# A change to a kernel

A Trainium2 kernel in raw Bass. Each change is traced through the code before it is run; then its result is given, and at the end why.

## The inputs

From the reference program:

~~~python
D_MODEL = 1024
BATCH = 1
SEQ = 512
DEPTH = 2
CHUNK = 64
Q_BLOCK = 128
D_MIX = D_MODEL
N_GROUPS = 4
GROUP_WIDTH = D_MIX // N_GROUPS
HEAD_DIM = 64
GROUP_HEADS = GROUP_WIDTH // HEAD_DIM
MLA_Q_LORA = D_MODEL // 4
MLA_KV_LORA = D_MODEL // 8
MLA_NOPE = HEAD_DIM
MLA_ROPE = HEAD_DIM // 2
MLA_V = HEAD_DIM
ROPE_BASE = 10000.0
DIFF_QK = HEAD_DIM // 2
IDX_HEADS = 8
IDX_DIM = 32
TOPK_MAX = 256
CONV_WIDTH = 3
NUM_BUCKETS = 32
MAX_DISTANCE = 128
N_BIAS_HEADS = 2 * GROUP_HEADS + GROUP_HEADS
NORM_EPS = 1e-6
NEG = -1e30
IN_COLS = sum(w for _, w in IN_SPLITS)
DEPTH_2 = 1
MIX_WIDTH = D_MODEL
N_HEADS = MIX_WIDTH // HEAD_DIM
N_HEADS_B = N_HEADS // 4
N_HEADS_A = N_HEADS - N_HEADS_B
WIDTH_A = N_HEADS_A * HEAD_DIM
WIDTH_B = N_HEADS_B * HEAD_DIM
DILATED_PATTERNS = ((128, 1), (512, 4), (2048, 16))
DIL_BLOCK = 128
MOBA_BLOCK = 256
MOBA_TOPK = 3
MOBA_QCHUNK = 64
N_MEM = 256
CROSS_HEADS = 4
CROSS_HEAD_DIM = D_MODEL // CROSS_HEADS
REL_BUCKETS = 32
def setup_inputs(seed=0):
    out = dict(first_inputs(seed))
    for name, value in second_inputs(seed + 1).items():
        if name != "x":
            out[name + "_2"] = value
    return out
def setup_inputs(seed=0):
    import zlib
    import numpy as np
    out = dict(_drawn_inputs(seed))
    spreads = {}
    factors = {'mla_qa_g': 8.0,
     'mla_kva_g': 7.48,
     'g_out_b_2': 3.321,
     'g_cross_2': 8.0,
     'g_mem_2': 8.0,
     'g_ffn2_2': 3.751}
    for name, (base, spread) in spreads.items():
        noise = np.random.default_rng([zlib.crc32(name.encode()), seed]).standard_normal(out[name].shape)
        drawn = base * np.exp(spread * noise) if base else spread * noise
        out[name] = __import__('jax').numpy.asarray(drawn.astype(out[name].dtype))
    for name, factor in factors.items():
        out[name] = (out[name] * factor).astype(out[name].dtype)
    return out
~~~

## The kernel

This version passes the check below. Parts that the changes do not touch are left out, as marked.

~~~python
from contextlib import ExitStack
import numpy as np
import concourse.bass as bass
from concourse import mybir
P = 128
S = 512
D = 1024
KC = D // P
NT = S // P
NQB = S // P
DEPTH = 2
CHUNK = 64
# ... lines 13 to 15 left out
MEM = 256
# ... lines 17 to 49 left out
J_QIDX, J_KIDX, J_KROPE, J_WIDX, J_CQ, J_CKV, J_BQ = 0, 2, 3, 4, 5, 7, 8
J_VT, J_VN = (16, 17, 19, 21), (18, 20, 22, 23)
J_GAB, J_UQ, J_UK, J_UV, J_GCD, J_D, J_SUBLN, J_OUT = 24, 28, 32, 34, 36, 40, 46, 50
# ... lines 53 to 55 left out
PREP = {SLOT_JOB[i - 2]: [i] for i in list(range(2, 23)) + list(range(28, LAYER_SLOTS + 2))}
PREP[J_GAB + 3], PREP[J_UV + 1] = [26], [27]
FFN_JOBS = 2 * FC + KC
FFN1_JOB = PRE_JOBS + DEPTH * LAYER_JOBS
MIX_FILL = {}
for _p in range(KC - 1):
# ... lines 62 to 73 stand in the diff
SUM_CHUNK = 4
FILL = {2 + 4 * n: j for n, j in enumerate(list(range(J_GCD, J_GCD + 4)) + list(range(J_D, J_D + 6)))}
SUB_SQ, SUB_SUM, SUB_MEAN, SUB_DIAG, SUB_SPREAD, SUB_OUT = 54, 55, 57, 59, 61, 63
Y_ORDER = (0, 1, 6, 7, 4, 2, 3, 5)
Y_STEP = dict(zip(Y_ORDER, (44, 45, 46, 47, 61, 65, 66, 70)))
LAST_STEP = LAYER_SM + LOOK + 5
R_NORM, R_LATENT, R_SUBLN, LAYER_ROOTS = 0, 1, 2, 3
R_FIRST, R_FFN1, R_MIX, R_MEM, R_HEADS, R_CROSS, R_FFN2, R_FINAL = range(DEPTH * LAYER_ROOTS, DEPTH * LAYER_ROOTS + 8)
N_FIRST, N_FFN1, N_MIX, N_CROSS, N_FFN2, N_FINAL = range(DEPTH, DEPTH + 6)
H_OF = {N_FIRST: 2, N_MIX: 3, N_CROSS: 4, N_FFN2: 5}
SM2, GR2, PR2 = DEPTH * LAYER_SM, DEPTH * LAYER_GR, DEPTH * LAYER_PAIRS
def split_no(n):
    if n < FFN1_AT:
        return n // LAYER_SLOTS * LAYER_SPLIT + n % LAYER_SLOTS - sum(n % LAYER_SLOTS > r for r in RAW)
    return n - DEPTH * len(RAW) - min(max(n - KV_AT, 0), 2 * KC)
# ... lines 89 to 100 left out
def unit2(a):
    return (a // 8, *PAIR_UNITS[a % 8])
# ... lines 103 to 111 left out
def build(nc, x, wstream, params, gains, tab1, tab2, hot1, hot2, rope, ident_in, mem, lines1, lines2, out):
    ctx = ExitStack()
    with ctx:
# ... lines 115 to 121 left out
        def sem(name):
            return ctx.enter_context(nc.semaphore(name))
        def bank(name):
            return ctx.enter_context(nc.psum_tensor(name, [P, S], F32))
        proj = [bank("proj0"), bank("proj1")]
        score = [bank("score0"), bank("score1")]
        turned = [bank("turned0"), bank("turned1")]
# ... lines 129 to 135 left out
        yT = sb("yT", [P, KC, S])
# ... lines 137 to 147 left out
        sq = prob
# ... lines 149 to 156 left out
        arena = sb("arena", [P, ARENA])
# ... lines 158 to 166 left out
        bias1 = view(N_B1 + 1, S)
        qidxT, kidxT, widx = view(2, S), view(S), view(NT, 8)
        qA, kA, krope = view(4, S), view(4, S), view(2, S)
        ropes = view(2, S)
        cqn, ckvn = qidxT, kidxT
        bqT, bkT, cqT, ckT = view(2, S), view(2, S), view(2, S), view(2, S)
        vA, vBC = view(NT, 4 * HD), view(NT, 8 * HD)
        dBC = view(4, S)
        dB, dC = dBC[:, 0:2, :], dBC[:, 2:4, :]
        dU = tmp
        index = view(NQB - 1, S)
        relu = dBC
        cbias = view(4, S)
# ... lines 180 to 186 left out
        xnat = view(NT, D)
        linebuf, hotbuf, tabbuf = view(2, FW), view(2, FW), view(2, 16)
        at[0] = 0
        bias2 = view(N_B2 + 1, S)
        qT2, kT2, v2 = view(2, S), view(2, S), view(2, S)
        vT2 = tanh
# ... lines 193 to 198 stand in the diff
        assert ARENA - 2 * FC * S >= B2_EARLY * S
        inner_hi = over("inner_hi", "arena", [P, FC, S], ARENA - 2 * FC * S)
        inner_lo = over("inner_lo", "arena", [P, FC, S], ARENA - FC * S)
        wload = [sem(f"wload{s}") for s in range(RING)]
        hi_ready = sem("hi_ready")
        lo_ready, pool_lo_ready = sem("lo_ready"), sem("pool_lo_ready")
        part_done = sem("part_done")
        x_loaded, consts_loaded, par_loaded = sem("x_loaded"), sem("consts_loaded"), sem("par_loaded")
        tab_loaded = [sem("tab1_loaded"), sem("tab2_loaded")]
        ones_set, line_saved = sem("ones_set"), sem("line_saved")
        bias1_loaded, bias2_loaded, mem_loaded = sem("bias1_loaded"), sem("bias2_loaded"), sem("mem_loaded")
        bias1_masked, zero2_set, gain2_ready = sem("bias1_masked"), sem("zero2_set"), sem("gain2_ready")
        job_done = sem("job_done")
        job_free = [sem("job_free0"), sem("job_free1")]
        sq_ready, sq_added, sum_done = sem("sq_ready"), sem("sq_added"), sem("sum_done")
        mean_ready, root_ready = sem("mean_ready"), sem("root_ready")
        spread_ready, spread_done = sem("spread_ready"), sem("spread_done")
        R_ready, R2_ready, x1_ready = sem("R_ready"), sem("R2_ready"), sem("x1_ready")
        hh_ready, h_ready = sem("hh_ready"), sem("h_ready")
        idx_done = sem("idx_done")
        relu_ready, idx_added = sem("relu_ready"), sem("idx_added")
        topk_step = sem("topk_step")
        mask_ready, cbias_ready = sem("mask_ready"), sem("cbias_ready")
        krope_moved, krope_step, kA_ready = sem("krope_moved"), sem("krope_step"), sem("kA_ready")
        latsq_ready, latsum_done, latent_ready = sem("latsq_ready"), sem("latsum_done"), sem("latent_ready")
        rope_step, qA_ready = sem("rope_step"), sem("qA_ready")
        tanh_ready, gate_ready = sem("tanh_ready"), sem("gate_ready")
        lam_step, lam_exp, lam_ready = sem("lam_step"), sem("lam_exp"), sem("lam_ready")
        conv_step = sem("conv_step")
        score_done = sem("score_done")
        min_ready, exp_ready = sem("min_ready"), sem("exp_ready")
        rrow_ready, diag_ready = sem("rrow_ready"), sem("diag_ready")
        turn_done, turn_out, pv_done = sem("turn_done"), sem("turn_out"), sem("pv_done")
        o_free = [sem("o_free0"), sem("o_free1")]
        oBsq_ready, y_done = sem("oBsq_ready"), sem("y_done")
# ... lines 234 to 240 stand in the diff
        ENDS = {g[0]: n for n, g in enumerate(GROUPS)}
        cbias_users = [a for a, u in enumerate(UNITS) if u[0] == "C" and u[2]]
        GATE_JOB = list(range(J_GAB, J_GAB + 4)) + list(range(J_GCD, J_GCD + 4))
        SPREAD_NO = {r: 2 * DEPTH + n for n, r in enumerate((R_FIRST, R_FFN1, R_MIX, R_HEADS, R_CROSS, R_FFN2))}
        spread = [tmp[:, :, :].rearrange("p a b -> p (a b)").rearrange("p (a b) -> p a b", b=P),
                  tanh[:, :, :].rearrange("p a b -> p (a b)").rearrange("p (a b) -> p a b", b=P)]
# ... lines 247 to 252 left out
        def wait_out(eng, L, *jobs):
            for j in jobs:
                eng.wait_ge(job_free[bank_of(j)], uses(L, j) + 1)
        def wait_out2(eng, *jobs):
            for j in jobs:
                eng.wait_ge(job_free[j % 2], j // 2 + 1)
        def slot_used(eng, n):
# ... lines 260 to 276 left out
            eng.wait_ge(job_done, MIX_JOB[what] + 1)
# ... lines 278 to 281 left out
        def _(sp):
# ... lines 283 to 285 left out
            sp.wait_ge(x_loaded, 16 * NT)
# ... lines 287 to 293 left out
            for h in range(N_B1):
                sp.dma_start(bias1[:, h, :], bass.AP(lines1.tensor, h * FW, [[1, P], [1, S]])).then_inc(bias1_loaded, 16)
            sp.dma_start(ropes[HD:HD + 32, :, :], rope).then_inc(bias1_loaded, 16)
            def load(n, s):
                src = wstream[n] if isinstance(n, int) else wstream[bass.ds(n, 1)].rearrange("a p n -> p (a n)")
                sp.dma_start(ring[:, s, :], src).then_inc(wload[s], 16)
# ... lines 300 to 314 left out
            def load_bias2(heads):
                for h in heads:
                    sp.dma_start(bias2[:, h, :], bass.AP(lines2.tensor, h * FW, [[1, P], [1, S]])).then_inc(bias2_loaded, 16)
# ... lines 318 to 321 left out
            sp.dma_start(memnat, mem.rearrange("(t p) d -> p t d", p=P)).then_inc(mem_loaded, 16)
# ... lines 323 to 325 left out
        def _(pool):
# ... lines 327 to 340 left out
            def add_squares(n):
                for c in range(1, KC - 1):
                    pool.wait_ge(sq_ready, n * KC + (c + 1))
                    if c > 1:
                        pool.wait_ge(sq_added, n * (KC - 2) + (c - 1))
                    pool.tensor_tensor(sq[:, 3, :], sq[:, 0, :] if c == 1 else sq[:, 3, :], sq[:, c % 3, :], ALU.add)\
                        .then_inc(sq_added, 1)
# ... lines 348 to 356 left out
            with pool.Fori(0, DEPTH) as L:
# ... lines 358 to 368 left out
                root(2 * NT)
# ... lines 370 to 373 left out
                for n, a in enumerate(cbias_users):
                    branch, pair, qb, h, m = UNITS[a]
                    if a > SUB_DIAG + 1 >= cbias_users[n - 1]:
                        wait_out(pool, L, J_SUBLN, J_SUBLN + 1)
                        root(4 * NT)
                    if n >= 4:
                        pool.wait_ge(min_ready, L * LAYER_SM + (cbias_users[n - 4] + 1))
                    pool.tensor_tensor(cbias[:, n % 4, 0:width(qb)], index[:, qb - 1, 0:width(qb)],
                                       rising(bias1[:, 8 + 2 * pair + h, :], width(qb)), ALU.add).then_inc(cbias_ready, 1)
                add_squares(L + 1)
                norm_root(L * 2 + 2)
            add_squares(N_FFN1)
            norm_root(SPREAD_NO[R_FFN1])
            add_squares(N_MIX)
            norm_root(SPREAD_NO[R_MIX])
            pool.wait_ge(job_done, FFN1_JOB + FFN_JOBS)
            pool.memset(bias2[:, N_B2, :], 0.0).then_inc(zero2_set, 1)
            for a in sorted(MIX_FILL):
                what, n = MIX_FILL[a]
                if what == "MSUM":
                    wait_out2(pool, MIX_JOB["MSUM", 0])
                    root(MEM // P)
# ... lines 396 to 401 stand in the diff
            norm_root(SPREAD_NO[R_CROSS])
            add_squares(N_FFN2)
            norm_root(SPREAD_NO[R_FFN2])
            add_squares(N_FINAL)
            norm_root(len(SPREAD_NO) + 2 * DEPTH)
        @block.tensor
        def _(pe):
            for n, heads in enumerate((N_B1, N_B2)):
                pe.wait_ge(tab_loaded[n], 32)
                for half in range(2):
                    j = BIAS_JOB + 2 * n + half
                    if j >= 2:
                        pe.wait_ge(job_free[j % 2], j // 2)
                    pe.matmul(proj[j % 2][0:heads, 0:FW // 2], tabbuf[0:34, n, 0:heads],
# ... lines 416 to 418 left out
            pe.wait_ge(x_loaded, 16 * NT)
            for c in range(KC):
                j = XT_JOB + c
                pe.wait_ge(job_free[j % 2], j // 2)
                for t in range(NT):
                    mm = pe.transpose(proj[j % 2][:, t * P:(t + 1) * P], xnat[:, t, c * P:(c + 1) * P], ident[:, :])
                mm.then_inc(job_done, 1)
            pe.wait_ge(ones_set, 5)
            def add_squares(to, col, chunk, first=False, blocks=NT, weights=None):
                w = ones[:, 0:1] if weights is None else weights
                n = w.shape[1]
                for t in range(blocks):
                    mm = pe.matmul(to[:, col + n * t:col + n * (t + 1)], chunk[:, t * P:(t + 1) * P], w,
                                   start=(first and t == 0), stop=False, skip_group_check=True)
                return mm
            def norm_sum(n):
# ... lines 435 to 437 left out
                add_squares(turned[0], 0, sq_last).then_inc(sum_done, 1)
            def spread_roots(to, factors, rows=P, row0=0, blocks=NT):
                for t in range(blocks):
                    mm = pe.matmul(to[row0:row0 + rows, t * P:(t + 1) * P], ones[:, 0:rows], factors[:, t, :],
                                   start=True, stop=True)
                return mm
            def norm_spread(r):
                pe.wait_ge(spread_ready, r + 1)
                spread_roots(turned[1], spread[0]).then_inc(spread_done, 1)
# ... lines 447 to 457 left out
            def attend(units, groups, emit_scores, emit_turn, emit_pv, fill):
                ends = {g[0]: n for n, g in enumerate(groups)}
                late = None
                for a in range(len(units) + LOOK + 1):
                    if a < len(units):
                        emit_scores(a)
                    if a - LOOK in ends:
                        emit_turn(ends[a - LOOK])
# ... lines 466 to 473 stand in the diff
                    pe.wait_ge(job_free[bank_of(j)], uses(L, j))
                def parts_ready(i):
                    if on_pool(i):
                        pe.wait_ge(pool_lo_ready, L * POOL_LOWS + (low_no(i) + 1))
                    else:
# ... lines 479 to 483 left out
                def in_job(j, first=False):
# ... lines 485 to 487 left out
                    products(proj[bank_of(j)][:, :], i % RING, i % 2, range(KC), hhi, hlo, chunk_of,
# ... lines 489 to 493 left out
                norm_spread(L * LAYER_ROOTS + R_NORM)
# ... lines 495 to 499 left out
                for t in range(NT):
# ... lines 501 to 531 left out
                spread_roots(turned[0], spread[0][:, NT:2 * NT, :]).then_inc(spread_done, 1)
# ... lines 533 to 589 left out
                def pv(g):
                    branch, pair, qb, h, m = UNITS[GROUPS[g][0]]
                    o = 2 * "ABC".index(branch) + pair
                    if o >= 2 and qb == 0 and h == 0:
                        pe.wait_ge(o_free[o % 2], L * 3 + (o // 2))
# ... lines 595 to 602 left out
                def fill(a):
                    if a in FILL:
                        in_job(FILL[a])
                    if a == SUB_SUM:
                        for pair in range(2):
                            j = J_SUBLN + pair
                            bank_free(j)
                            pe.wait_ge(oBsq_ready, L * 2 + (pair + 1))
                            add_squares(proj[bank_of(j)], 0, oBsq[:, pair, :], True, weights=halves[:, :]).then_inc(job_done, 1)
                    if a == SUB_SPREAD:
                        pe.wait_ge(spread_ready, L * LAYER_ROOTS + (R_SUBLN + 1))
                        for pair in range(2):
                            j = J_SUBLN + 2 + pair
                            bank_free(j)
                            for h in range(2):
                                mm = spread_roots(proj[bank_of(j)], spread[pair][:, NT * h:NT * (h + 1), :], HD, h * HD)
                            mm.then_inc(job_done, 1)
# ... lines 620 to 627 left out
            def bank2(j):
                pe.wait_ge(job_free[j % 2], j // 2)
# ... lines 630 to 640 left out
            def ffn(j0, n0, norm, r):
                s0 = low_no(n0)
                def up_jobs(i, first=()):
                    for s in range(4):
                        j = j0 + s
                        pe.wait_ge(job_free[j % 2], i * 2 + j // 2)
                        pe.wait_ge(lo_ready, i * 4 + (s0 + s + 1))
                        products(proj[j % 2][:, :], s, s % 2, range(KC), hhi, hlo, chunk_of,
# ... lines 649 to 651 left out
                def second_norm():
                    norm_sum(N_FFN1)
                    norm_spread(R_FFN1)
                up_jobs(0, (lambda: norm_spread(r), second_norm) if r == R_FIRST else (lambda: norm_spread(r),))
# ... lines 656 to 658 left out
                with pe.Fori(0, 2) as i:
                    for c in range(4):
                        j = j1 + c
                        pe.wait_ge(job_free[j % 2], i * 2 + j // 2)
                        for u in range(3):
                            s = 3 * c + u
                            pe.wait_ge(lo_ready, i * 12 + (s1 + s + 1))
                            blocks = range(8 * u, min(8 * u + 8, FC))
                            if c == 0:
                                pe.wait_ge(inner_ready, (r != R_FIRST) * FC + blocks[-1] + 1)
                            products(proj[j % 2][:, :], s % RING, s % 2, blocks, inner_hi, inner_lo, chunk_of,
                                     first=(u == 0), last=(u == 2)).then_inc(job_done if u == 2 else part_done, 1)
# ... lines 671 to 676 stand in the diff
                    return
                b = bank2(j)
                if what == "VN":
                    wait_out2(pe, MIX_JOB["VT", n])
                    for t in range(NT):
                        mm = pe.transpose(b[:, t * P:(t + 1) * P], vT2[:, n % 2, t * P:(t + 1) * P], ident[:, :])
                elif what == "MT":
                    pe.wait_ge(mem_loaded, 16)
                    for t in range(2):
                        mm = pe.transpose(b[:, t * P:(t + 1) * P], memnat[:, t, n * P:(n + 1) * P], ident[:, :])
                elif what == "MSUM":
                    pe.wait_ge(memsq_ready, KC)
                    for c in range(KC):
                        mm = add_squares(b, 0, memsq[:, c, :], c == 0, MEM // P)
                elif what == "MROOT":
                    pe.wait_ge(spread_ready, R_MEM + 1)
                    mm = spread_roots(b, spread[0], blocks=MEM // P)
                mm.then_inc(job_done, 1)
            def scores2(a):
                pair, qb, h = unit2(a)
                if a % 8 == 0:
                    wait_out2(pe, MIX_JOB["K", pair], MIX_JOB["VN", pair])
# ... lines 699 to 702 left out
            def turn2(g, kbs):
                pe.wait_ge(turn_out, GR2 + g - 1)
                pe.wait_ge(diag_ready, SM2 + g + 1)
                for kb in range(kbs):
                    mm = pe.matmul(turned[g % 2][:, kb * P:(kb + 1) * P], prob[:, g % 4, kb * P:(kb + 1) * P],
                                   diag[:, g % 4, :], start=True, stop=True)
                mm.then_inc(turn_done, 1)
            def pv2(g):
                pair, qb, h = unit2(g)
                if g % 8 == 0:
                    pe.wait_ge(o_free[pair % 2], (PR2 + pair) // 2)
                pe.wait_ge(turn_out, GR2 + g + 1)
                for kb in range(qb + 1):
                    at_v = kb * P + h * HD
# ... lines 717 to 733 stand in the diff
                if n == 0:
                    wait_out2(pe, MIX_JOB["MROOT", 0])
                    pe.wait_ge(memN_ready, KC - 1)
                at = KV_AT + n
                pe.wait_ge(wload[at % RING], 16 * (at // RING + 1))
                w = ring[:, at % RING, :]
                if n < KC:
                    for k in range(KC):
                        mm = pe.matmul(b[:, 0:MEM], w[:, k * P:(k + 1) * P], memN[:, k, :], start=(k == 0), stop=(k == KC - 1))
                else:
                    for t in range(2):
                        for k in range(KC):
# ... lines 746 to 757 stand in the diff
                    job2(MIX_JOB[what, c], at + c, hhi, ylo, (lambda k: pe.wait_ge(y_ready, y0 + k + 1)) if c == 0 else None)
            out_jobs("OUT", MIXOUT_AT, KC * DEPTH)
            for c in range(KC):
                job2(MIX_JOB["CQ", c], CQ_AT + c, hhi, hlo, h_there(N_CROSS) if c == 0 else None)
                if c == 0:
                    norm_spread(R_CROSS)
            wait_out2(pe, MIX_JOB["CQ", KC - 2], MIX_JOB["CQ", KC - 1])
            def scores3(a):
# ... lines 766 to 768 left out
                for i in range(2):
                    mm = pe.matmul(score[a % 2][:, 0:MEM], cqT2[:, 2 * h + i, qb * P:(qb + 1) * P], ckT2[:, 2 * h + i, :],
                                   start=(i == 0), stop=(i == 1))
                mm.then_inc(score_done, 1)
            def pv3(g):
                h, qb = g // 4, g % 4
                pe.wait_ge(turn_out, GR2 + 64 + g + 1)
                for i in range(2):
                    if qb == 0:
                        pe.wait_ge(o_free[i], (PR2 + 8) // 2 + h)
                    for kb in range(2):
                        mm = pe.matmul(opsum[i][:, qb * P:(qb + 1) * P], cv2[:, kb, (2 * h + i) * P:(2 * h + i + 1) * P],
                                       pT[:, g % 2, kb * P:(kb + 1) * P], start=(kb == 0), stop=(kb == 1))
                mm.then_inc(pv_done, 1)
            attend(range(16), [(a, [a]) for a in range(16)], scores3, lambda g: turn2(64 + g, 2), pv3, lambda a: None)
            out_jobs("CO", CO_AT, KC * (DEPTH + 1))
# ... lines 785 to 796 left out
        def _(act):
# ... lines 798 to 802 left out
            for n, heads in enumerate((N_B1, N_B2)):
                for half in range(2):
                    j = BIAS_JOB + 2 * n + half
                    act.wait_ge(job_done, j + 1)
                    act.activation(linebuf[0:heads, n, half * (FW // 2):(half + 1) * (FW // 2)],
                                   proj[j % 2][0:heads, 0:FW // 2], ACT.Copy, scale=-1.0).then_inc(job_free[j % 2], 1)
            def square(n, c):
                if 3 <= c < KC - 1:
                    act.wait_ge(sq_added, n * (KC - 2) + max(1, c - 3))
                act.activation(sq[:, c % 3, :] if c < KC - 1 else sq_last, xT[:, c, :], ACT.Square).then_inc(sq_ready, 1)
            def high(src, dst, ready, scale=1.0):
                act.activation(rounded(dst), src, ACT.Copy, scale=scale).then_inc(ready, 1)
# ... lines 815 to 832 left out
            def copy_R(spreads):
                act.wait_ge(spread_done, spreads)
                act.activation(R[:, :], turned[1][:, :], ACT.Copy).then_inc(R_ready, 1)
# ... lines 836 to 839 left out
            def copy_turned(g, W, turns, pvs):
# ... lines 841 to 843 left out
                act.activation(pT[:, g, 0:W], turned[g][:, 0:W], ACT.Copy).then_inc(turn_out, 1)
# ... lines 845 to 850 left out
            with act.Fori(0, DEPTH) as L:
# ... lines 852 to 854 left out
                def copy(j, dst, scale=1.0, cols=S):
                    src = take(j)
                    act.activation(dst, src[:, 0:cols], ACT.Copy, scale=scale).then_inc(job_free[bank_of(j)], 1)
# ... lines 858 to 870 left out
                act.activation(krope[HD:HD + 32, 1, :], krope[HD + 32:P, 1, :], ACT.Copy).then_inc(krope_moved, 1)
# ... lines 872 to 879 left out
                for n in range(3):
                    wait_out(act, L, J_CQ + n)
                    act.activation(sq[:, n, :], cqn[:, n, :] if n < 2 else ckvn, ACT.Square).then_inc(latsq_ready, 1)
# ... lines 883 to 885 left out
                for j in range(J_VT[0], J_GAB):
                    if j in J_VT:
                        prepare_after(j)
                    else:
                        n = J_VN.index(j)
                        src = take(j)
                        act.activation(vBC[:, :, n * P:(n + 1) * P], src[:, :].rearrange("p (t c) -> p t c", c=P), ACT.Copy)\
                            .then_inc(job_free[bank_of(j)], 1)
                def gate(n):
# ... lines 895 to 897 left out
                    act.activation(tanh[:, n % 2, :], yT[:, n, :], ACT.Tanh, scale=0.5).then_inc(tanh_ready, 1)
# ... lines 899 to 904 left out
                for h in range(4):
                    src = take(J_UQ + h)
                    act.activation(qA[0:96, h, :], src[0:96, :], ACT.Copy, scale=-(96 ** -0.5))
                    act.activation(swq[HD:HD + 32, h, :], src[96:P, :], ACT.Copy, scale=-(96 ** -0.5)).then_inc(job_free[bank_of(J_UQ + h)], 1)
                for pair in range(2):
                    src = take(J_UK + pair)
                    act.activation(kA[0:HD, 2 * pair, :], src[0:HD, :], ACT.Copy)
                    act.activation(kA[0:HD, 2 * pair + 1, :], src[HD:P, :], ACT.Copy).then_inc(job_free[bank_of(J_UK + pair)], 1)
                for half in range(2):
                    src = take(J_UV + half)
                    act.activation(vA[:, 2 * half:2 * half + 2, :], src[:, :].rearrange("p (t c) -> p t c", c=256), ACT.Copy)\
                        .then_inc(job_free[bank_of(J_UV + half)], 1)
                prepare_after(J_UV + 1)
                def high_y(c):
                    if c in (0, 1, 4, 5):
                        act.wait_ge(o_free[c % 2], L * 3 + (1 if c < 2 else 3))
# ... lines 921 to 924 left out
                for a in range(LAST_STEP):
# ... lines 926 to 937 left out
                    if a == SUB_SQ:
                        for pair in range(2):
                            act.wait_ge(o_free[pair], L * 3 + 2)
                            act.activation(oBsq[:, pair, :], oB[:, pair, :], ACT.Square).then_inc(oBsq_ready, 1)
# ... lines 942 to 959 left out
            def ffn(j0, n0, f, norm):
                def up_jobs(i):
                    for s in range(2):
                        j = j0 + 2 * s
                        prepare_up(i, 2 * s)
                        act.wait_ge(job_free[j % 2], i * 2 + (j // 2 + 1))
# ... lines 966 to 968 left out
                        act.activation(rounded(inner_hi[:, bass.ds(i * 2 + s, 1), :].rearrange("p a n -> p (a n)")
                                               if not isinstance(i, int) else inner_hi[:, 2 * i + s, :]),
                                       tmp[:, s, :], ACT.Copy).then_inc(inner_split, 1)
# ... lines 972 to 982 left out
                    if t % 3 == 2:
                        c = t // 3
                        if c < KC - 1:
                            wait_out2(act, j0 + 2 * FC + c)
                            square(norm, c)
# ... lines 988 to 993 stand in the diff
                    if slot_after(what, n) < KV_AT:
                        make_high2(slot_after(what, n), half)
# ... lines 996 to 1001 stand in the diff
                    wait_out2(act, j)
                    act.activation(memsq[:, n, :], memT[:, n, :], ACT.Square).then_inc(memsq_ready, 1)
                if what == "VN":
                    act.wait_ge(job_done, j + 1)
                    if n >= 2:
                        act.wait_ge(pv_done, GR2 + 8 * (n - 1))
# ... lines 1008 to 1015 stand in the diff
                    softmax_exp(SM2 + a + 1, a % 4, width(unit2(a)[1]))
# ... lines 1017 to 1042 stand in the diff
            make_high2(MIXOUT_AT + 1)
            def out_jobs(what, at, norm):
                for c in range(KC):
                    make_high2(at + c + 2)
                    if c < KC - 1:
                        wait_out2(act, MIX_JOB[what, c])
                        square(norm, c)
            out_jobs("OUT", MIXOUT_AT, N_CROSS)
            high_h(lambda c: gain[:, G_CROSS + c:G_CROSS + c + 1], N_CROSS, lambda: wait_out2(act, MIX_JOB["OUT", KC - 1]))
# ... lines 1052 to 1054 left out
            for a in range(16 + LOOK + 4):
                if LOOK <= a < 16 + LOOK:
                    g = a - LOOK
                    copy_turned(g % 2, MEM, GR2 + 64 + g + 1, GR2 + 64 + g - 1)
                if a < 16:
                    softmax_exp(SM2 + 64 + a + 1, a % 4, MEM)
                if a >= LOOK + 6 and (a - LOOK - 6) % 4 == 0:
                    h = (a - LOOK - 6) // 4
                    for i in range(2):
                        act.wait_ge(o_free[i], (PR2 + 8) // 2 + h + 1)
                        high_y2(2 * h + i)
            out_jobs("CO", CO_AT, N_FFN2)
            high_h(lambda c: gain[:, G_FFN2 + c:G_FFN2 + c + 1], N_FFN2, lambda: wait_out2(act, MIX_JOB["CO", KC - 1]))
# ... lines 1068 to 1072 left out
            for n in range(8):
# ... lines 1074 to 1076 left out
                act.activation(onat[:, t, half * S:(half + 1) * S], proj[j % 2][:, :], ACT.Copy, scale=ms[:, t:t + 1])\
                    .then_inc(job_free[j % 2], 1)
# ... lines 1079 to 1081 left out
            act.wait_ge(out_saved, 16 * NT)
        @block.vector
        def _(dve):
# ... lines 1085 to 1093 left out
            def low_y(count, c):
                dve.wait_ge(y_hi, count)
                dve.tensor_tensor(rounded(ylo[:, c, :]), yT[:, c, :], hhi[:, c, :], ALU.subtract).then_inc(y_ready, 1)
# ... lines 1097 to 1105 left out
            def norm(n, h8, r, gain_of):
# ... lines 1107 to 1109 left out
                mean_squares(turned[0], ((0, 0, NT, D),)).then_inc(mean_ready, 1)
                for c in range(SUM_CHUNK + 1, KC):
                    low_h(h8, c, gain_of(c))
                spread_diag(r, spread[0], range(NT)).then_inc(spread_ready, 1)
# ... lines 1114 to 1130 left out
            def residual(j_done, j, c, scale):
                dve.wait_ge(job_done, j_done)
                dve.scalar_tensor_tensor(xT[:, c, :], proj[j % 2][:, :], scale, xT[:, c, :], ALU.mult, ALU.add)\
                    .then_inc(job_free[j % 2], 1)
# ... lines 1135 to 1138 left out
            for c in range(KC):
                j = XT_JOB + c
                dve.wait_ge(job_done, j + 1)
                dve.tensor_copy(xT[:, c, :], proj[j % 2][:, :]).then_inc(job_free[j % 2], 1)
# ... lines 1143 to 1147 left out
            with dve.Fori(0, DEPTH) as L:
# ... lines 1149 to 1156 left out
                def out_of(j, dst, scale=1.0):
                    scaled(dst, take(j)[:, :], R[:, :], scale).then_inc(job_free[bank_of(j)], 1)
                dve.wait_ge(par_loaded, L * 16 + 16)
                norm(L, L * KC, L * LAYER_ROOTS + R_NORM, lambda c: par[:, P_NORM + c:P_NORM + c + 1])
                for i in range(2):
                    a = P_LAM + 64 * i
                    dve.tensor_tensor_reduce(lamtmp[:, 32 * i:32 * i + 32],
                                             par[:, a:a + 32], par[:, a + 32:a + 64], 1.0, 0.0,
                                             ALU.mult, ALU.add, lam[:, i:i + 1]).then_inc(lam_step, 1)
# ... lines 1166 to 1169 left out
                src = take(J_KROPE)
                scaled(wT, src[0:8, :], R[0:8, :], 1.0 / 16)
                scaled(krope[HD:HD + 32, 0, :], src[HD:HD + 32, :], R[HD:HD + 32, :])
                scaled(krope[HD + 32:P, 1, :], src[HD + 32:P, :], R[HD + 32:P, :]).then_inc(job_free[bank_of(J_KROPE)], 1)
                prepare_after(J_KROPE)
                wait_out(dve, L, J_WIDX)
                for n in range(IDX_UNITS):
# ... lines 1177 to 1182 left out
                    else:
                        dve.wait_ge(idx_added, L * IDX_UNITS + (n - 2))
                        dve.scalar_tensor_tensor(index[:, qb - 1, 0:W], relu[:, n % 4, 0:W], w, index[:, qb - 1, 0:W],
                                                 ALU.mult, ALU.add).then_inc(idx_added, 1)
# ... lines 1187 to 1216 left out
                mean_squares(turned[0], ((0, 0, NT, 256), (NT, NT, NT, 128))).then_inc(mean_ready, 1)
# ... lines 1218 to 1225 left out
                spread_diag(L * LAYER_ROOTS + R_LATENT, spread[0], range(2 * NT)).then_inc(spread_ready, 1)
# ... lines 1227 to 1256 left out
                dve.tensor_tensor(qA[r, :, :], qA[r, :, :], swq[r, :, :], ALU.add).then_inc(qA_ready, 1)
# ... lines 1258 to 1268 left out
                def o_out(pair6):
                    branch, pair = pair6 // 2, pair6 % 2
                    dve.wait_ge(pv_done, L * LAYER_GR + 8 * (pair6 + 1))
                    if branch == 1:
                        dve.tensor_copy(oB[:, pair, :], opsum[pair6 % 2][:, :]).then_inc(o_free[pair6 % 2], 1)
                    else:
                        c = 2 * branch + pair
                        dve.wait_ge(gate_ready, L * 8 + (c + 1))
                        dve.tensor_tensor(yT[:, c, :], opsum[pair6 % 2][:, :], yT[:, c, :], ALU.mult)\
                            .then_inc(o_free[pair6 % 2], 1)
                def conv(j, part):
# ... lines 1280 to 1289 left out
                    if part in (1, 2):
                        late = part
                        dve.wait_ge(conv_step, s0 + (1 + late))
                        dve.scalar_tensor_tensor(dC[:, i, late:S], dU[:, i, 0:S - late], w[2 - late], dC[:, i, late:S],
                                                 ALU.mult, ALU.add).then_inc(conv_step, 1)
                    if part == 3:
# ... lines 1296 to 1299 left out
                        dve.tensor_tensor(yT[:, 6 + i, :], dC[:, i, :], yT[:, 6 + i, :], ALU.mult).then_inc(y_done, 1)
# ... lines 1301 to 1304 left out
                for a in range(LAST_STEP):
# ... lines 1306 to 1327 left out
                    if a == SUB_MEAN:
                        for pair in range(2):
                            ins = mean_squares(take(J_SUBLN + pair), ((8 * pair, 0, 2 * NT, HD),))
                            ins.then_inc(job_free[bank_of(J_SUBLN + pair)], 1)
# ... lines 1332 to 1336 left out
                    if a == SUB_OUT:
                        for pair in range(2):
                            j = J_SUBLN + 2 + pair
                            dve.scalar_tensor_tensor(oB[:, pair, :], oB[:, pair, :], lam[:, 6:7], take(j)[:, :],
                                                     ALU.mult, ALU.mult).then_inc(job_free[bank_of(j)], 1)
                            wait_out(dve, L, j)
                            dve.wait_ge(gate_ready, L * 8 + (2 + pair + 1))
                            dve.tensor_tensor(yT[:, 2 + pair, :], oB[:, pair, :], yT[:, 2 + pair, :], ALU.mult).then_inc(y_done, 1)
# ... lines 1345 to 1352 left out
            def ffn(j0, n0, f, norm8):
                s0 = split_no(n0)
                def up_jobs(i, first=False):
                    for s in range(2):
# ... lines 1357 to 1359 left out
                        scaled(tmp[:, s, :], proj[j % 2][:, :], R[:, :]).then_inc(job_free[j % 2], 1)
# ... lines 1361 to 1363 left out
                        dve.wait_ge(tanh_ready, c + (DEPTH * 8 + f * FC + 1))
# ... lines 1365 to 1368 left out
                        dve.tensor_tensor(tmp[:, s, :], tmp[:, s, :], proj[(j + 1) % 2][:, :], ALU.mult)\
                            .then_inc(job_free[(j + 1) % 2], 1)
                        dve.wait_ge(job_free[(j + 1) % 2], i * 2 + ((j + 1) // 2 + 1))
# ... lines 1372 to 1390 left out
            dve.wait_ge(R_ready, DEPTH + 1)
# ... lines 1392 to 1395 left out
            mean_squares(turned[0], ((0, 0, NT, D),)).then_inc(mean_ready, 1)
            spread_diag(R_FFN1, spread[0], range(NT)).then_inc(spread_ready, 1)
            dve.wait_ge(spread_done, SPREAD_NO[R_FFN1] + 1)
            dve.tensor_tensor(R[:, :], R[:, :], turned[1][:, :], ALU.mult).then_inc(R2_ready, 1)
# ... lines 1400 to 1402 left out
            dve.wait_ge(R_ready, DEPTH + 2)
            def after_mix(what, n):
                j = MIX_JOB[what, n]
                if what in ("Q", "K", "VT"):
                    dve.wait_ge(job_done, j + 1)
                    scaled({"Q": qT2, "K": kT2, "VT": vT2}[what][:, n % 2, :], proj[j % 2][:, :], R[:, :],
                           -(HD ** -0.5) if what == "Q" else 1.0).then_inc(job_free[j % 2], 1)
# ... lines 1410 to 1412 left out
                if what == "MSUM":
                    dve.wait_ge(job_done, j + 1)
                    mean_squares(proj[j % 2], ((0, 0, MEM // P, D),)).then_inc(job_free[j % 2], 1)
                if what == "MROOT":
                    dve.wait_ge(job_done, j + 1)
                    for c in range(KC):
                        dve.scalar_tensor_tensor(memN[:, c, :], memT[:, c, :], gain_of(G_MEM)(c), proj[j % 2][:, 0:MEM],
                                                 ALU.mult, ALU.mult)\
                            .then_inc(*((memN_ready, 1) if c < KC - 1 else (job_free[j % 2], 1)))
            def o_out2(pair):
                dve.wait_ge(pv_done, GR2 + 8 * (pair + 1))
                dve.tensor_copy(yT[:, pair, :], opsum[pair % 2][:, :]).then_inc(o_free[pair % 2], 1)
            for what in MIX_ORDER[:4 + KC]:
# ... lines 1426 to 1428 left out
            for a in range(64 + LOOK + 3):
                if a < 64:
                    pair, qb, h = unit2(a)
# ... lines 1432 to 1434 left out
                    row_rsum(SM2 + a, (a - 1) % 4)
                if 2 <= a < 64 + 2:
                    row_diag(SM2 + a - 1, (a - 2) % 4)
                if a >= 7 + LOOK + 2 and (a - 7 - LOOK - 2) % 8 == 0:
                    o_out2((a - 7 - LOOK - 2) // 8)
                if a - 1 in MIX_FILL:
# ... lines 1441 to 1454 stand in the diff
            def out_jobs(what, at):
                for c in range(KC):
                    residual(MIX_JOB[what, c] + 1, MIX_JOB[what, c], c, 1.0)
                    make_low2(at + c + 2)
            out_jobs("OUT", MIXOUT_AT)
            norm(N_CROSS, H_OF[N_CROSS] * KC, R_CROSS, gain_of(G_CROSS))
            dve.wait_ge(R_ready, DEPTH + 3)
            for c in range(KC):
                j = MIX_JOB["CQ", c]
                dve.wait_ge(job_done, j + 1)
                scaled(cqT2[:, c, :], proj[j % 2][:, :], R[:, :], -1.0 / 16).then_inc(job_free[j % 2], 1)
                make_low2(CQ_AT + c + 2)
            def o_out3(h):
                dve.wait_ge(pv_done, GR2 + 64 + 4 * (h + 1))
                for i in range(2):
                    dve.tensor_copy(yT[:, 2 * h + i, :], opsum[i][:, :]).then_inc(o_free[i], 1)
            for a in range(16 + LOOK + 4):
                if a < 16:
                    scores_there(SM2 + 64 + a + 1, GR2 + 64 + a - 3)
                    row_min(a % 4, MEM, score[a % 2], bias2[:, N_B2, 0:MEM])
# ... lines 1475 to 1478 left out
                if a >= LOOK + 5 and (a - LOOK - 5) % 4 == 0:
                    o_out3((a - LOOK - 5) // 4)
                if a >= LOOK + 6 and (a - LOOK - 6) % 4 == 0:
# ... lines 1482 to 1485 left out
            dve.wait_ge(R_ready, DEPTH + 4)
            ffn(FFN2_JOB, FFN2_AT, 1, N_FINAL)
            for c in range(KC):
                wait_out2(dve, FINAL_JOB - KC + c)
                dve.tensor_scalar(yT[:, c, :], xT[:, c, :], gain_of(G_FINAL)(c), None, ALU.mult).then_inc(xg_ready, 1)
            dve.wait_ge(sum_done, N_FINAL + 1)
            mean_squares(turned[0], ((0, 0, NT, D),)).then_inc(mean_ready, 1)
# ... lines 1493 to 1592 left out
~~~

## The check

Each version is built for the chip and then run in the instruction-level simulator with its race detector on. The run must end, and the outputs must be finite and agree with the reference within bounds. A version can fail by a data race, a semaphore race, a deadlock, NaN or inf, wrong values, a read of memory that it has not written, or a refusal by the build. The simulator fills memory that was never written with NaN and refuses most reads of bytes that still belong to an earlier tile.

## Change 1, to the kernel above

~~~diff
--- before.py
+++ after.py
@@ -62,12 +62,16 @@
     for _at, _what in ((0, "Q"), (2, "K"), (4, "VT"), (6, "VN")):
         MIX_FILL[8 * _p + _at] = (_what, _p + 1)
 MIX_FILL[9], MIX_FILL[19] = ("MSUM", 0), ("MROOT", 0)
+KV_EARLY, KV_MID = 11, 13
+for _n in range(KV_EARLY):
+    MIX_FILL[55 + _n] = ("KV", _n)
 MIX_ORDER = [(w, 0) for w in ("Q", "K", "VT", "VN")] + [("MT", c) for c in range(KC)] \
-    + [MIX_FILL[a] for a in sorted(MIX_FILL)] + [("KV", n) for n in range(2 * KC)] \
+    + [MIX_FILL[a] for a in sorted(MIX_FILL)] + [("KV", n) for n in range(KV_EARLY, 2 * KC)] \
     + [(w, c) for w in ("OUT", "CQ", "CO") for c in range(KC)]
 MIX_JOB = {what: FFN1_JOB + FFN_JOBS + n for n, what in enumerate(MIX_ORDER)}
 FFN2_JOB = FFN1_JOB + FFN_JOBS + len(MIX_ORDER)
 FINAL_JOB = FFN2_JOB + FFN_JOBS
+GROUP2 = 6
 IDX_UNITS = 8 * (NQB - 1)
 LAYER_SM, LAYER_GR, LAYER_PAIRS = 64, 48, 6
 LOOK = 3
@@ -193,6 +197,7 @@
         at2 = at[0]
         memnat, memT, memN = view(2, D), view(KC, MEM), view(KC, MEM)
         memsq = memN
+        o2sq = memnat[:, :, 0:S]
         ckT2, cv2, cqT2 = view(KC, MEM), view(2, D), view(KC, S)
         at[0] = at2
         onat = view(NT, D)
@@ -234,7 +239,8 @@
         y_hi, y_ready = sem("y_hi"), sem("y_ready")
         ffn_step, inner_done, inner_split = sem("ffn_step"), sem("inner_done"), sem("inner_split")
         inner_ready = sem("inner_ready")
-        o2sq_ready, o2sq_used, heads_ready = sem("o2sq_ready"), sem("o2sq_used"), sem("heads_ready")
+        o2sq_ready, o2sq_added, o2sum_done = sem("o2sq_ready"), sem("o2sq_added"), sem("o2sum_done")
+        heads_ready = sem("heads_ready")
         memsq_ready, memN_ready = sem("memsq_ready"), sem("memN_ready")
         xg_ready, out_saved = sem("xg_ready"), sem("out_saved")
         UNITS, GROUPS = layer_units(), layer_groups()
@@ -396,6 +402,12 @@
                 elif what in ("Q", "K", "VT") and slot_after(what, n) < KV_AT:
                     after = slot_after(what, n)
                     make_low(after % RING, after % 2, split_no(after) + 1)
+                if a % 8 == 6 and 16 < a:
+                    pair = a // 8 - 1
+                    pool.wait_ge(o2sq_ready, pair + 1)
+                    if pair > 1:
+                        pool.wait_ge(o2sq_added, pair - 1)
+                    pool.tensor_tensor(o2sq[:, 0, :], o2sq[:, 0, :], o2sq[:, 1, :], ALU.add).then_inc(o2sq_added, 1)
             pool.wait_ge(mean_ready, SPREAD_NO[R_HEADS] + 1)
             root(2 * NT)
             add_squares(N_CROSS)
@@ -466,8 +478,7 @@
                     if late is not None:
                         emit_pv(late)
                     late = ends.get(a - LOOK)
-                    if a < len(units):
-                        fill(a)
+                    fill(a)
                 assert late is None
             with pe.Fori(0, DEPTH) as L:
                 def bank_free(j):
@@ -671,6 +682,9 @@
             ffn(FFN1_JOB, FFN1_AT, N_FIRST, R_FIRST)
             def mix_job(what, n):
                 j = MIX_JOB[what, n]
+                if what == "KV":
+                    kv_job(n)
+                    return
                 if what in ("Q", "K", "VT"):
                     at = PAIR_AT + 3 * n + ("Q", "K", "VT").index(what)
                     job2(j, at, hhi, hlo, h_there(N_MIX) if at == PAIR_AT else None)
@@ -717,17 +731,6 @@
                     mm = pe.matmul(opsum[pair % 2][h * HD:(h + 1) * HD, qb * P:(qb + 1) * P], v2[:, pair % 2, at_v:at_v + HD],
                                    pT[:, g % 2, kb * P:(kb + 1) * P], start=(kb == 0), stop=(kb == qb))
                 mm.then_inc(pv_done, 1)
-            for what in MIX_ORDER[:2]:
-                mix_job(*what)
-                if what == ("Q", 0):
-                    norm_spread(R_MIX)
-            for what in MIX_ORDER[2:4 + KC]:
-                mix_job(*what)
-            attend(range(64), [(a, [a]) for a in range(64)], scores2, lambda g: turn2(g, unit2(g)[1] + 1), pv2,
-                   lambda a: mix_job(*MIX_FILL[a]) if a in MIX_FILL else None)
-            for c in range(KC):
-                pe.wait_ge(o2sq_ready, c + 1)
-                add_squares(turned[0], NT * (c // 6), sq[:, c % 4, :], c == 0).then_inc(o2sq_used, 1)
             def kv_job(n):
                 j = MIX_JOB["KV", n]
                 b = bank2(j)
@@ -746,12 +749,26 @@
                             mm = pe.matmul(b[:, t * P:(t + 1) * P], memN[:, k, t * P:(t + 1) * P], w[:, k * P:(k + 1) * P],
                                            start=(k == 0), stop=(k == KC - 1))
                 mm.then_inc(job_done, 1)
-            for n in range(KC):
+            for what in MIX_ORDER[:2]:
+                mix_job(*what)
+                if what == ("Q", 0):
+                    norm_spread(R_MIX)
+            for what in MIX_ORDER[2:4 + KC]:
+                mix_job(*what)
+            attend(range(64), [(a, [a]) for a in range(64)], scores2, lambda g: turn2(g, unit2(g)[1] + 1), pv2,
+                   lambda a: mix_job(*MIX_FILL[a]) if a in MIX_FILL else None)
+            pe.wait_ge(o2sq_added, GROUP2 - 1)
+            add_squares(turned[0], 0, o2sq[:, 0, :], True)
+            pe.wait_ge(o2sq_ready, KC - 1)
+            add_squares(turned[0], NT, o2sq[:, 1, :])
+            pe.wait_ge(o2sq_ready, KC)
+            add_squares(turned[0], NT, sq[:, 0, :]).then_inc(o2sum_done, 1)
+            for n in range(KV_EARLY, KV_MID):
                 kv_job(n)
             pe.wait_ge(spread_ready, R_HEADS + 1)
             spread_roots(turned[1], spread[0][:, 0:NT, :])
             spread_roots(turned[0], spread[0][:, NT:2 * NT, :]).then_inc(spread_done, 1)
-            for n in range(KC, 2 * KC):
+            for n in range(KV_MID, 2 * KC):
                 kv_job(n)
             def out_jobs(what, at, y0):
                 for c in range(KC):
@@ -988,6 +1005,15 @@
             ffn(FFN1_JOB, FFN1_AT, 0, N_MIX)
             high_h(lambda c: gain[:, G_MIX + c:G_MIX + c + 1], N_MIX, lambda: wait_out2(act, FFN1_JOB + FFN_JOBS - 1))
             copy_R(SPREAD_NO[R_MIX] + 1)
+            def kv_copy(n):
+                j = MIX_JOB["KV", n]
+                act.wait_ge(job_done, j + 1)
+                if n < KC:
+                    dst, src = ckT2[:, n, :], proj[j % 2][:, 0:MEM]
+                else:
+                    dst = cv2[:, :, (n - KC) * P:(n - KC + 1) * P]
+                    src = proj[j % 2][:, 0:MEM].rearrange("p (t c) -> p t c", c=P)
+                act.activation(dst, src, ACT.Copy).then_inc(job_free[j % 2], 1)
             def after_mix(what, n, half=None):
                 j = MIX_JOB[what, n]
                 if what in ("Q", "K", "VT"):
@@ -996,6 +1022,8 @@
                     return
                 if half == 1:
                     return
+                if what == "KV":
+                    kv_copy(n)
                 if what == "MT":
                     act.wait_ge(job_done, j + 1)
                     act.activation(memT[:, n, :], proj[j % 2][:, 0:MEM], ACT.Copy).then_inc(job_free[j % 2], 1)
@@ -1008,8 +1036,11 @@
                     act.activation(v2[:, n % 2, :], proj[j % 2][:, :], ACT.Copy).then_inc(job_free[j % 2], 1)
             for what in MIX_ORDER[:4 + KC]:
                 after_mix(*what)
-            for a in range(64 + LOOK):
-                if a >= LOOK:
+            def square_heads(c, to):
+                act.wait_ge(o_free[c % 2], (PR2 + c) // 2 + 1)
+                act.activation(to, yT[:, c, :], ACT.Square).then_inc(o2sq_ready, 1)
+            for a in range(64 + LOOK + 2):
+                if LOOK <= a < 64 + LOOK:
                     g = a - LOOK
                     copy_turned(g % 2, width(unit2(g)[1]), GR2 + g + 1, GR2 + g - 1)
                 if a < 64:
@@ -1017,26 +1048,19 @@
                 for half in range(2):
                     if a - 1 - half in MIX_FILL:
                         after_mix(*MIX_FILL[a - 1 - half], half)
-            for c in range(KC):
-                act.wait_ge(o_free[c % 2], (PR2 + c) // 2 + 1)
-                if c >= 4:
-                    act.wait_ge(o2sq_used, c - 3)
-                act.activation(sq[:, c % 4, :], yT[:, c, :], ACT.Square).then_inc(o2sq_ready, 1)
-            def kv_copy(n):
-                j = MIX_JOB["KV", n]
-                act.wait_ge(job_done, j + 1)
-                if n < KC:
-                    dst, src = ckT2[:, n, :], proj[j % 2][:, 0:MEM]
-                else:
-                    dst = cv2[:, :, (n - KC) * P:(n - KC + 1) * P]
-                    src = proj[j % 2][:, 0:MEM].rearrange("p (t c) -> p t c", c=P)
-                act.activation(dst, src, ACT.Copy).then_inc(job_free[j % 2], 1)
+                if a % 8 == 6 and a >= 14:
+                    c = a // 8 - 1
+                    if c >= 2:
+                        act.wait_ge(o2sq_added, c - 1)
+                    square_heads(c, o2sq[:, min(c, 1), :])
+            square_heads(KC - 1, sq[:, 0, :])
             def high_y2(c):
                 high(yT[:, c, :], hhi[:, c, :], y_hi)
-            for n in range(KC):
+            for n in range(KV_EARLY, KV_MID):
                 kv_copy(n)
             for c in range(KC):
-                kv_copy(KC + c)
+                if KV_MID + c < 2 * KC:
+                    kv_copy(KV_MID + c)
                 act.wait_ge(heads_ready, c + 1)
                 high_y2(c)
             make_high2(MIXOUT_AT)
@@ -1441,14 +1465,16 @@
                     after_mix(*MIX_FILL[a - 1])
                 if a == 14:
                     spread_diag(R_MEM, spread[0], range(MEM // P)).then_inc(spread_ready, 1)
-            dve.wait_ge(o2sq_used, KC)
+            dve.wait_ge(o2sum_done, 1)
             mean_squares(turned[0], ((0, 0, NT, 768), (NT, NT, NT, 256))).then_inc(mean_ready, 1)
             spread_diag(R_HEADS, spread[0], range(2 * NT)).then_inc(spread_ready, 1)
             dve.wait_ge(spread_done, SPREAD_NO[R_HEADS] + 1)
             for c in range(KC):
                 dve.scalar_tensor_tensor(yT[:, c, :], yT[:, c, :], gain_of(G_OUT)(c), turned[1 - c // 6][:, :],
                                          ALU.mult, ALU.mult).then_inc(heads_ready, 1)
-            for c in range(KC):
+                if c >= 2:
+                    low_y(KC * DEPTH + c - 1, c - 2)
+            for c in range(KC - 2, KC):
                 low_y(KC * DEPTH + c + 1, c)
             make_low2(MIXOUT_AT)
             make_low2(MIXOUT_AT + 1)
~~~

### Trace

1. Hunks in the diff's order.
 - Schedule: `MIX_FILL[55..65]` gets `("KV", 0..10)`; `MIX_ORDER` keeps KV 11 to 15 after the fill jobs; `GROUP2 = 6`.
 - Buffers: `o2sq = memnat[:, :, 0:S]`, two chunks of S columns.
 - Semaphores: `o2sq_used` goes; `o2sq_added` and `o2sum_done` come.
 - Pool: a new add inside `for a in sorted(MIX_FILL)`, on `o2sq[:, 0, :]`.
 - PE `attend`: `fill(a)` now runs in the drain steps too.
 - PE: `mix_job` handles KV, `kv_job` moves up, and the head sums read `o2sq` and `sq[:, 0, :]` into `turned[0]`.
 - Activation: `kv_copy` moves up, `square_heads` is added, and the loop runs two steps longer.
 - Vector: waits `o2sum_done`, and `low_y` is interleaved with the scaling.

2. Do the new keys overwrite old ones? `_p` runs 0 to 6, so the old keys end at 8 * 6 + 6 = 54, plus 9 and 19. Keys 55 to 65 are free. `MIX_JOB` numbers KV 0 to 10 after them and KV 11 to 15 next, which is the issue order on PE. `bank2(j)` waits `job_free[j % 2]` at `j // 2`, so every proj bank still waits for the copy of job j-2. KV 10 at step 65 falls within `range(len(units) + LOOK + 1)` = 0 to 67, because `fill(a)` is no longer guarded. Activation reaches `a - 1 = 65` at a = 66, within range(69). For the layer attention, the printed FILL keys end at 38 and the printed special steps at 61; lines 620 to 627 are left out.

3. Is `memN` complete before KV 0 at step 55? MROOT is filled at 19, and `kv_job(0)` waits `wait_out2(pe, MIX_JOB["MROOT", 0])` and `memN_ready` at KC - 1. The seven memN increments and the job_free increment cover all eight chunks. Closed. The slot waits of the ring are partly left out; the printed one uses `MIX_JOB[what] + 1`, which follows the new numbering.

4. Is `memnat` free when `o2sq` is first written? It is read by the MT transposes, in `MIX_ORDER[:4 + KC]`. Activation waits `job_done` for each MT before copying `memT`, and then writes `o2sq[:, 0, :]` at a = 14. Closed. The shape [P, 2, S] fits in [P, 2, D].

5. Activation's squares by hand. `a % 8 == 6 and a >= 14` gives a = 14, 22, ..., 62, so c = 0, 1, ..., 6. Chunk 0 goes to `o2sq[:, 0, :]`; c = 1 to 6 go to `o2sq[:, 1, :]`. For c >= 2 it waits `o2sq_added >= c - 1`: c = 2 waits 1, c = 6 waits 5. So at c = 6 the five adds of chunks 1 to 5 are done, and the square of chunk 6 stands alone in slot 1. `square_heads(7)` writes `sq[:, 0, :]`. The `o2sq_ready` total is 8.

6. Pool's adds by hand. The condition is `a % 8 == 6 and 16 < a`, over keys of `MIX_FILL`. Key 22 gives `pair = 22 // 8 - 1` = 1; key 30 gives 2; 38 gives 3; 46 gives 4; 54 gives 5. Does the loop stop there? The old keys end at 54, but the change itself adds 55 to 65, and 62 is ("KV", 7). 62 % 8 = 6 and 62 // 8 - 1 = 6, so a sixth add runs with pair = 6. It waits `o2sq_ready >= 7` and `o2sq_added >= 5`. Step 5 supplies both, so it does not stall; it executes `o2sq[:, 0, :] + o2sq[:, 1, :]` into `o2sq[:, 0, :]`. The block is at loop level beside the if/elif on `what`, and no bound by `GROUP2` is printed in it. `o2sq_added` ends at 6.

7. What that add does to the data. The intended first group is chunks 0 to 5: `mean_squares(turned[0], ((0, 0, NT, 768), (NT, NT, NT, 256)))` divides by 768 = 6 * 128. With the sixth add, slot 0 holds chunks 0 to 6, so the first mean would be too large by chunk 6's squares, and chunk 6 is also counted in the second group.

8. Is PE's read of slot 0 ordered with that add? PE does `pe.wait_ge(o2sq_added, GROUP2 - 1)`, which is 5, and then `add_squares(turned[0], 0, o2sq[:, 0, :], True)`. Value 5 is met by the pair 5 add. The sixth add waits on Activation's seventh square and on Pool's own fifth add, neither of which depends on PE's read. PE's read waits only for value 5; its next wait, `o2sq_ready >= KC - 1`, comes after the read and concerns Activation. No instruction waits `o2sq_added >= 6`. Could PE reach the sixth add through something earlier in attend? PE's fill waits concern `job_free`, scores, `turn_out` and the like, and none of them waits for Pool's sixth add. Pool's remaining printed work after 62 is `mean_ready`, behind the Vector engine's wait on `o2sum_done`: that orders later Pool instructions, not the sixth add. The Trainium skill's overview page says the engines run in parallel and synchronise only through semaphores, and that unsynchronised access to the same memory is a hazard. So PE's read and Pool's write of `o2sq[:, 0, :]` have no order.

9. Could the run stop before that? Pool at 22 waits `o2sq_ready >= 2`; Activation's c = 1 at a = 22 needs `o_free` from the Vector engine at step 20 (`o_out2(1)`, 12 + 8). Activation at a = 30 waits the Pool add of 22. No cycle: the next Pool work, for key 24, is not needed before it.

10. Head sums in `turned[0]`. The first matmul starts the bank, which clears its written bits; the columns from NT on are then overwritten first and accumulated afterwards, as the skill's PSUM page gives it. The last even turn, g = 62, was copied before `pv2(62)`, which waits `turn_out`. `o2sum_done` sits on the last matmul, and PE completes matmuls in program order. Closed.

11. Interleaved `low_y`. At c = 2 it waits `y_hi` at KC * DEPTH + 1 for chunk 0, produced by Activation's `high_y2(0)` after `heads_ready >= 1`. At c = 7 it asks for chunk 5, with count +6. The tail asks +7 and +8. Activation's `kv_copy(13 + c)` for c = 0 to 2 depends on PE after its spread matmuls, which need only `spread_ready`. No cycle.

12. Weighing. The Pool add at key 62 is certain, and it conflicts with PE's read without any wait between them. With the race detector on, that is reported at the access, before the wrong head norm of step 7 could reach an output. The wrong values are the second candidate, if the detector saw an incidental order. The forecast is a data race on `o2sq[:, 0, :]` between Pool's sixth add and PE's first head-sum matmuls.

Verdict before the run: it fails with a data race (chance of passing: 3 in 100).

### Result

The version failed with a data race.

~~~text
RaceCondition: Single-core race (core 0)
READ(arena) without proper synchronization with prior op WRITE(arena) which is Pool instruction #134, but this READ is only synchronized with Pool instructions through #133.
Prior Instruction I-1167 :  PL TensorTensor wait:S[o2sq_added]>=5 out=[dt.float32@arena_set+11776:[[27304, 128], [1, 512]]] in=[dt.float32@arena_set+11776:[[27304, 128], [1, 512]], dt.float32@arena_set+12800:[[27304, 128], [1, 512]]] op=AluOpType.add  update:S[o2sq_added]++1
Current Instruction I-5709 :  PE Matmult wait:S[o2sq_added]>=5 out=[dt.float32@turned0_set:[[512, 128], [1, 1]]] in=[dt.float32@ones_set:[[128, 128], [1, 1]], dt.float32@arena_set+11776:[[27304, 128], [1, 128]]] start_tensor_calc=True stop_tensor_calc=False tile_size=(128, 128) tile_position=(0, 0) 
~~~

## Trying a fix

Step 6 found it and step 8 showed the missing order: Pool instruction #134, I-1167, is the add for key 62, while PE's Matmult I-5709 waits `o2sq_added` >= 5 and is synchronised only through #133. A bound must end Pool's adds at pair GROUP2 - 1 = 5.

~~~diff
--- before.py
+++ after.py
@@ -403,5 +403,5 @@
                     after = slot_after(what, n)
                     make_low(after % RING, after % 2, split_no(after) + 1)
-                if a % 8 == 6 and 16 < a:
+                if a % 8 == 6 and 16 < a < 8 * (GROUP2 + 1):
                     pair = a // 8 - 1
                     pool.wait_ge(o2sq_ready, pair + 1)
~~~

The bound is 56, so keys 22 to 54 give pairs 1 to 5 and key 62 gives none. `o2sq_added` ends at 5, which meets Activation's last wait and PE's wait, and slot 0 keeps chunks 0 to 5 for the divisor 768. The patch brings no new wait. The remaining risk is a fault that the race hid, likely in left-out buffers behind the earlier `low_y` or the KV ring slots; a pass is more likely. Chance of passing: 88 in 100.

The patched version passed the check.

The patched version passed in the simulator and was not run on a chip. The run confirms that nothing else in the change fails this check. The bound cures the fault: it removes the write, adds no wait, and gives up no overlap and no part of the change. Raising PE's wait to 6 would order the read but leave chunk 6 in the first sum, so the Pool condition is the place to mend.

## Why change 1 failed

The rule is in the code and the message: a wait for a count orders the read after the adds that it counts. A further add to the same bytes must itself be ordered before the read or after it, and the sixth add is neither. Its increment alone would be harmless, because it is ordered after the five that PE's wait counts; what races is its write of slot 0. Before the change Pool added no head squares: PE read each chunk from `sq` after `o2sq_ready`, and Activation waited `o2sq_used` before it wrote a slot again.

A chip could give wrong values (not run): the Trainium skill's architecture page calls unsynchronised access a real hazard, and if the add lands first the group divided by 768 also contains chunk 6.

The trace in hindsight. The forecast was right. Step 6 decided it by running the keys to 62, and step 8 named the pair of accesses and the missing order; both hold. The wrong first mean of step 7 comes from the same sixth add, and the patched version does not have it. The simulator pass also bears out, for the simulator only, the closures on `memnat` reuse, the drain fills, `turned[0]` and the interleaved `low_y`. Step 3 left the ring slot waits to partly unprinted lines, and step 2 did the same for the layer's fill; the verdict used neither.

To carry over. When a change adds keys to a schedule that it also tests with a modulus, run that test over the new keys up to the last one, and compare the number of increments with the count the consumer waits for.
